# Adaptive-LayerNorm block: two SwiGLU networks around an RG-LRU and convolution mixer

A Trainium2 kernel in Tile, and a series of changes to it. Each change is traced through the code, then its result is given.

The kernel runs a feed-forward network, a mixer with recurrent and convolution branches, and a second feed-forward network over 512 tokens of width 1024, with conditioned layer norms between them. Weights stream through two `raw` slots and are split into a high and a low F32R part by `hi` and `lo`, and each product is three matmuls into PSUM; some feed-forward blocks use a seven-product Strassen scheme over half-token quadrants. Vector, scalar and GpSimd instructions work on tiles of the shared 14-slot `pairs` pool, and slower work is spread out through `defer`, `later` and a credit that `background` spends. Semaphores and slots are derived from the tiles that each instruction reads and writes, so the order in which the code issues instructions fixes which value each reader gets.

## The inputs

The reference program's inputs, by name, type and shape:

~~~text
x: float32 [1, 512, 1024]
c: float32 [1, 1024]
ada_w: float32 [1024, 9216]
ada_b: float32 [9216]
ffn1_w_gate: float32 [1024, 2816]
ffn1_w_up: float32 [1024, 2816]
ffn1_w_down: float32 [2816, 1024]
ln1_g: float32 [1024]
ln1_b: float32 [1024]
w_in: float32 [1024, 6144]
rnn_conv_w: float32 [4, 1024]
rnn_conv_b: float32 [1024]
rglru_w_r: float32 [8, 128, 128]
rglru_b_r: float32 [1024]
rglru_w_i: float32 [8, 128, 128]
rglru_b_i: float32 [1024]
rglru_lambda: float32 [1024]
rnn_w_proj: float32 [1024, 1024]
conf_dw_w: float32 [31, 1024]
conf_dw_b: float32 [1024]
conf_ln_g: float32 [1024]
conf_ln_b: float32 [1024]
conf_w_proj: float32 [1024, 1024]
mix_w_out: float32 [1024, 1024]
ln2_g: float32 [1024]
ln2_b: float32 [1024]
ffn2_w_gate: float32 [1024, 2816]
ffn2_w_up: float32 [1024, 2816]
ffn2_w_down: float32 [2816, 1024]
ln3_g: float32 [1024]
ln3_b: float32 [1024]
~~~

## The kernel

This version passes the check below. Parts that the changes do not touch are left out, as marked.

~~~python
from contextlib import ExitStack
import numpy as np
import concourse.bacc as bacc
import concourse.bass as bass
import concourse.tile as tile
from concourse import mybir
from concourse.bass_utils import run_bass_kernel_spmd
F32 = mybir.dt.float32
F32R = mybir.dt.float32r
AF = mybir.ActivationFunctionType
ALU = mybir.AluOpType
P = 128
T = 512
HT = 256
D = 1024
KC = D // P
ALPHA = 2.0 ** 0.25
EPS = 1e-5
NTAP = 31
PARTS = [(0, 8), (8, 6), (14, 8)]
NPAIR = 14
NSPLIT = 6
TAP = 0.66
LC_MEAN, LC_SUMS = 7, 2
HALVES = (slice(0, HT), slice(HT, T))
FULL = slice(0, T)
_VECS = [
    ("ada_b", 9), ("ln1_g", 1), ("ln1_b", 1), ("rnn_conv_w", 4), ("rnn_conv_b", 1),
    ("rglru_b_r", 1), ("rglru_b_i", 1), ("rglru_lambda", 1),
    ("conf_dw_w", NTAP), ("conf_dw_b", 1), ("conf_ln_g", 1), ("conf_ln_b", 1),
    ("ln2_g", 1), ("ln2_b", 1), ("ln3_g", 1), ("ln3_b", 1),
]
_OFF = {}
_n = 0
for _name, _rows in _VECS:
    _OFF[_name] = _n
    _n += _rows * KC
NFIRST = _OFF["ln1_g"]
IDENT0 = _n
NPRM = _n + P
SH1, SC1, G1, SH2, SC2, G2, SH3, SC3, G3 = range(9)
ADA = [(m, k) for m in (G1, SC2, SH2, G2, SC3, SH3, G3) for k in range(KC)]
STRASSEN = (1024, 1024, 1024, 512)
HI_AHEAD, LO_AHEAD = 4, 3
class Body:
    def __init__(self, ctx, tc, d, stream):
        self.tc, self.nc, self.d = tc, tc.nc, d
        nc = self.nc
        pool = lambda name, bufs, **kw: ctx.enter_context(tc.tile_pool(name=name, bufs=bufs, **kw))
        self.const = pool("const", 1)
        self.pairs = pool("pairs", NPAIR)
        self.rawp = pool("raw", 2)
        self.hip = pool("whi", NSPLIT)
        self.lop = pool("wlo", NSPLIT)
        self.tiny = pool("tiny", 2)
        psum = bass.MemoryType.PSUM
        self.mmp = pool("mm", 6, space=psum)
        self.stp = pool("st", 2, space=psum)
        c = lambda name, shape, dt=F32: self.const.tile(shape, dt, name=name)
        self.sc = self.pair("silu_c")
        self.row = self.pair("row")[0:1]
        nc.sync.dma_start(out=self.row, in_=d["c"].rearrange("p (a b) -> p a b", a=2))
        self.prm = c("prm", [P, NPRM])
        self.ident = self.prm[:, IDENT0 : IDENT0 + P]
        self.ones = c("ones", [P, P])
        nc.vector.memset(self.ones, 1.0)
        self.inv_d = c("inv_d", [P, P])
        nc.vector.memset(self.inv_d, 1.0 / D)
        self.inv_2c = c("inv_2c", [P, P], F32R)
        nc.vector.memset(self.inv_2c.bitcast(F32), 1.0 / (2 * P))
# ... lines 71 to 94 left out
    def vec(self, name, row=0):
        o = _OFF[name] + row * KC
        return self.prm[:, o : o + KC]
    def col(self, name, k, row=0):
        o = _OFF[name] + row * KC + k
        return self.prm[:, o : o + 1]
    def modv(self, j):
        return self.mod[:, j * KC : (j + 1) * KC]
    def new_drv(self):
        i = self.ndrv
        self.ndrv += 1
        return self.drv[:, i * KC : (i + 1) * KC]
    def pair(self, name):
        return self.pairs.tile([P, 2, T], F32, tag="p", name=name)
    def bank(self, name):
        return self.mmp.tile([P, T], F32, tag="mm", name=name)
    def stat(self, name):
        return self.stp.tile([P, T], F32, tag="st", name=name)
    def hi(self, out, src):
        self.nc.scalar.copy(out=out, in_=src)
    def lo(self, out, src, hi, engine=None):
        (engine or self.nc.vector).tensor_tensor(out=out, in0=src, in1=hi.bitcast(F32), op=ALU.subtract)
    def defer(self, slots, fn):
        self.due.setdefault(self.time + slots, []).append(fn)
# ... lines 119 to 127 left out
    def checkpoint(self):
# ... lines 129 to 134 left out
        self.background()
    def later(self, cost, fn):
        self.back.append((cost, fn))
    def until(self, condition):
        self.back.append((None, condition))
    def background(self):
        self.credit = min(self.credit, 0.0) + self.budget / 2
        while self.credit > 0 and self.conv_step():
            pass
        if self.waiting or self.active:
            return
        while self.back and self.credit > 0:
            cost, fn = self.back[0]
            if cost is None and not fn():
                return
            self.back.pop(0)
            if cost is not None:
                self.credit -= cost
                fn()
    def drain(self):
        while self.back or self.due or self.waiting or self.active or self.quick:
            self.budget = 1e9
            self.checkpoint()
            self.time += 1
            for fn in self.due.pop(self.time, ()):
                fn()
        self.budget = 0.0
    def load_to(self, s):
        while len(self.raws) <= min(s, len(self.slabs) - 1):
            j = len(self.raws)
            src, widths = self.slabs[j]
            raw = self.rawp.tile([P, 2048], F32, tag="raw", name=f"raw{j}")
# ... lines 167 to 172 left out
    def is_strassen(self, i):
        return i < len(self.units) and self.slabs[self.units[i][0]][1] is STRASSEN
# ... lines 175 to 197 left out
    def hi_to(self, i):
        while len(self.his) <= min(i, len(self.units) - 1):
# ... lines 200 to 202 left out
            t = self.hip.tile([P, 1024], F32R, tag="hi", name=f"whi{j}")
            self.hi(t[:, :n], self.source(j))
            self.his.append(t)
    def lo_to(self, i):
        self.hi_to(i)
        while len(self.los) <= min(i, len(self.units) - 1):
            j = len(self.los)
            s, o, n = self.units[j]
            t = self.lop.tile([P, 1024], F32R, tag="lo", name=f"wlo{j}")
            self.lo(t[:, :n], self.source(j), self.his[j][:, :n], self.lo_engine)
            self.los.append(t)
    def unit(self):
        self.slot()
        return self.take()
    def take(self):
        i = self.cur
        self.cur += 1
        self.lo_to(i)
        return self.his[i], self.los[i]
    def mm(self, ps, w, x, first, last, more=False):
        t = self.nc.tensor
        t.matmul(ps, lhsT=w[0], rhs=x[0], start=first, stop=False, skip_group_check=more)
        t.matmul(ps, lhsT=w[0], rhs=x[1], start=False, stop=False, skip_group_check=more)
        t.matmul(ps, lhsT=w[1], rhs=x[0], start=False, stop=last, skip_group_check=more)
    def chunk_mm(self, ps, w, x, k, n, cols=FULL):
        b = slice(k * P, (k + 1) * P)
        self.mm(ps[:, cols], (w[0][:, b], w[1][:, b]), (x[0][:, k, cols], x[1][:, k, cols]), k == 0, k == n - 1)
    def group(self, ps, w, x, n=KC, cols=FULL):
        for k in range(n):
            if k == n // 2 and cols is FULL:
                self.checkpoint()
            self.chunk_mm(ps, w, x, k, n, cols)
    def forms(self, at, gg=None, bb=None):
        v, X = self.nc.vector, self.X
        f, self.T4 = {}, {}
        def quadrant(p, h):
            t = f[p, h] = self.pair(f"q{p}{h}").rearrange("p a (b c) -> p (a b) c", b=2)
            if gg is None:
                hi, lo = (x[:, p::2, HALVES[h]] for x in self.U)
                v.tensor_tensor(out=t, in0=hi.bitcast(F32), in1=lo.bitcast(F32), op=ALU.add)
                return
            for m in range(4):
                k = 2 * m + p
                x, a, b = X[:, k, HALVES[h]], gg[:, k : k + 1], bb[:, k : k + 1]
                if p == h:
                    v.tensor_scalar(out=t[:, m, :], in0=x, scalar1=a, scalar2=b, op0=ALU.mult, op1=ALU.add)
                else:
                    self.nc.scalar.activation(out=t[:, m, :], in_=x, func=AF.Identity, scale=a, bias=b)
        def split(n, src):
            hi, lo = (self.pair(f"T{n}{x}").bitcast(F32R).rearrange("p a (b c) -> p (a b) c", b=2) for x in "hl")
            self.T4[n] = hi, lo
            self.hi(hi, src)
            return lambda: self.lo(lo, src, hi)
        def sub(out, a, b):
            v.tensor_tensor(out=out, in0=a, in1=b, op=ALU.subtract)
        lows = {}
        def one():
            sub(f[0, 0], f[0, 1], f[0, 0])
            quadrant(1, 1)
        def two():
            lows[1] = split(1, f[0, 0])
            quadrant(1, 0)
            sub(f[0, 1], f[1, 1], f[0, 1])
            sub(f[1, 1], f[1, 1], f[0, 0])
        def three():
            lows[2] = split(2, f[1, 1])
            lows[3] = split(3, f[0, 1])
            lows[1]()
            sub(f[1, 0], f[1, 0], f[1, 1])
        def four():
            lows[4] = split(4, f[1, 0])
            lows[2]()
            lows[3]()
        quadrant(0, 1)
        quadrant(0, 0)
        for n, fn in enumerate((one, two, three, four, lambda: lows[4]())):
            self.defer(at + n, fn)
    def tick(self):
        self.time += 1
        for fn in self.due.pop(self.time, ()):
            fn()
    def strassen(self, j, before, lead):
# ... lines 285 to 288 left out
        u, w = self.his[i : i + 4], self.los[i : i + 4]
        b, c, a = (self.bank(n)[:, :HT] for n in ("sb", "sc", "sa"))
        t = self.pair(f"sn{j}")
        p1, d1, p5, d2 = t[:, 0, :HT], t[:, 0, HT:], t[:, 1, :HT], t[:, 1, HT:]
        def quad(p, h):
            return [(self.U[0][:, 2 * k + p, HALVES[h]], self.U[1][:, 2 * k + p, HALVES[h]]) for k in range(4)]
        def form(n):
            return [(self.T4[n][0][:, k, :], self.T4[n][1][:, k, :]) for k in range(4)]
        def product(ps, q, half, x, first=False):
            for k in range(4):
                o = slice(half * T + k * P, half * T + (k + 1) * P)
                self.mm(ps, (u[q][:, o], w[q][:, o]), x[k], first and k == 0, k == 3, not first)
        def ahead(n, lo=False):
            if i + 4 + n < len(self.units):
                (self.lo_to if lo else self.hi_to)(i + 4 + n)
        def sums(half):
            if self.is_strassen(i + 4):
                self.sums_to(self.units[i + 4][0], half)
        before = [lambda: None] * (4 - len(before)) + list(before)
        self.tick()
        product(b, 0, 0, quad(0, 0), first=True)
        lead()
        sums(0)
        ahead(0)
        product(c, 1, 0, form(1), first=True)
        s.copy(out=p1, in_=b)
        before.pop(0)()
        ahead(0, True)
        product(b, 1, 1, form(2))
        s.copy(out=p5, in_=c)
        before.pop(0)()
        sums(1)
        product(a, 0, 1, quad(1, 0), first=True)
        s.copy(out=d1, in_=b)
        ahead(1)
        before.pop(0)()
        self.tick()
        product(b, 2, 0, form(3))
        v.tensor_tensor(out=p1, in0=a, in1=p1, op=ALU.add)
        ahead(1, True)
        product(c, 2, 1, quad(1, 1))
        s.copy(out=d2, in_=b)
        before.pop(0)()
        ahead(2)
        product(b, 3, 0, form(4))
        v.tensor_tensor(out=d2, in0=p5, in1=d2, op=ALU.add)
        v.tensor_tensor(out=d1, in0=c, in1=d1, op=ALU.add)
        ahead(2, True)
        ahead(3)
        ahead(3, True)
        h = t[:, 0, :]
        hi = self.H[0][:, j, :]
        def silu():
            s.activation(out=h, in_=h, func=AF.Silu)
        def mult():
            v.tensor_tensor(out=p1, in0=b, in1=p1, op=ALU.mult)
            v.tensor_tensor(out=d1, in0=d2, in1=d1, op=ALU.mult)
        return silu, mult, lambda: self.hi(hi, h), lambda: self.lo(self.H[1][:, j, :], h, hi)
    def ada_sum(self, raw, j):
        self.nc.vector.scalar_tensor_tensor(out=raw, in0=raw, scalar=1.0, in1=self.sc, op0=ALU.mult, op1=ALU.mult,
                                            accum_out=self.mod[:, j : j + 1])
    def ada_queue(self):
        raws = []
        def load():
            if len(raws) < len(ADA):
                m, k = ADA[len(raws)]
                raws.append(self.pair(f"ada{m}_{k}").rearrange("p a b -> p (a b)"))
                self.nc.sync.dma_start(out=raws[-1], in_=self.d["ada"][m, k])
        def step(i):
            m, k = ADA[i]
            self.ada_sum(raws[i], m * KC + k)
            load()
            if k == 0 and i:
                bias(ADA[i - 1][0])
        def bias(m):
            self.nc.vector.tensor_tensor(out=self.modv(m), in0=self.modv(m), in1=self.vec("ada_b", m), op=ALU.add)
        for _ in range(4):
            load()
        for i in range(len(ADA)):
            self.later(1.14, lambda i=i: step(i))
        self.later(0.0, lambda: bias(ADA[-1][0]))
    def gate_col(self, g, weight):
        v = self.new_drv()
        self.nc.vector.tensor_scalar(out=v, in0=self.modv(g), scalar1=1.0, scalar2=weight, op0=ALU.add, op1=ALU.mult)
        return v
    def affine_cols(self, g, b, sc, sh):
        v = self.nc.vector
        gg, bb, ag, ab = (self.new_drv() for _ in range(4))
        v.scalar_tensor_tensor(out=gg, in0=self.modv(sc), scalar=1.0, in1=self.vec(g), op0=ALU.add, op1=ALU.mult)
        v.scalar_tensor_tensor(out=bb, in0=self.modv(sc), scalar=1.0, in1=self.vec(b), op0=ALU.add, op1=ALU.mult)
        v.tensor_tensor(out=bb, in0=bb, in1=self.modv(sh), op=ALU.add)
        v.tensor_scalar(out=ag, in0=self.vec(g), scalar1=ALPHA, scalar2=None, op0=ALU.mult)
        v.tensor_scalar(out=ab, in0=self.vec(b), scalar1=ALPHA, scalar2=None, op0=ALU.mult)
        return gg, bb, ag, ab
    def scale_residual(self, ag, ab, at=0):
        def one(m):
            x = self.X[:, m, :]
            self.nc.gpsimd.tensor_scalar(out=x, in0=x, scalar1=ag[:, m : m + 1], scalar2=ab[:, m : m + 1],
                                         op0=ALU.mult, op1=ALU.add)
        for m in range(KC):
            self.defer(at + m + 1, lambda m=m: one(m))
    def token_means(self, ps, srcs, n):
        nb = n // P
        for j, src in enumerate(srcs):
            for i in range(nb):
                self.nc.tensor.matmul(ps[:, j * nb + i : j * nb + i + 1], lhsT=src[:, i * P : (i + 1) * P],
                                      rhs=self.inv_d[:, 0:1], start=True, stop=True)
    def deviation(self, nm, sq, mean):
        v = self.nc.vector
        nb = sq.shape[1]
        tl = lambda n: self.tiny.tile([P, nb], F32, tag=n, name=f"{nm}_{n}")
        va, y = tl("va"), tl("y")
        if mean is None:
            v.tensor_scalar(out=va, in0=sq, scalar1=EPS, scalar2=None, op0=ALU.add)
        else:
            w = tl("w")
            v.tensor_copy(out=w, in_=mean)
            v.tensor_tensor(out=w, in0=w, in1=w, op=ALU.mult)
            v.tensor_tensor(out=va, in0=sq, in1=w, op=ALU.subtract)
            v.tensor_scalar(out=va, in0=va, scalar1=0.0, scalar2=EPS, op0=ALU.max, op1=ALU.add)
        self.nc.gpsimd.tensor_tensor(out=y, in0=va, in1=self.half[:, :nb], op=ALU.pow)
        return y
# ... lines 411 to 421 left out
    def over(row, n):
        return row.unsqueeze(1).broadcast_to([P, n, row.shape[1]])
    def tail(self, name, x, g, cuts):
# ... lines 425 to 431 left out
        class Tail:
            def product(self_, h, i):
                self.group(banks[i], units[i], x, KC, cuts[h])
            def residual(self_, h, i):
                c, m = cuts[h], 4 + i
                v.scalar_tensor_tensor(out=X[:, m, c], in0=banks[i][:, c], scalar=g[:, m : m + 1], in1=X[:, m, c],
                                       op0=ALU.mult, op1=ALU.add)
            def square(self_, h, p):
                sq = st[h][p] = self.pair(f"{name}_sq{h}{p}")[:, :, : size[h]]
                nc.scalar.activation(out=sq, in_=X[:, 2 * p : 2 * p + 2, cuts[h]], func=AF.Square)
            def sums(self_, h, p):
                c = cuts[h]
                v.tensor_tensor(out=s2[:, :, c], in0=s2[:, :, c], in1=X[:, 2 * p : 2 * p + 2, c], op=ALU.add)
                v.tensor_tensor(out=q2[:, :, c], in0=q2[:, :, c], in1=st[h][p], op=ALU.add)
# ... lines 446 to 456 left out
            def stats_before(self_, h):
                n, t, nb = size[h], st[h]["t"], size[h] // P
                st[h]["mu"] = self.stat(f"{name}_mean{h}")[:, :n]
                st[h]["rs"] = self.bank(f"{name}_rs{h}")[:, :n]
                tok = st[h]["tok"] = self.bank(f"{name}_tok{h}")
                self.token_means(tok, [t[:, 0, :], t[:, 1, :]], n)
                nc.tensor.matmul(st[h]["mu"], lhsT=self.inv_d, rhs=t[:, 0, :n], start=True, stop=False)
            def stats_last(self_, h, meanwhile):
                m, n, nb, tok = KC - 1, size[h], size[h] // P, st[h]["tok"]
                xs = X[:, m, cuts[h]]
                sq = self.pair(f"{name}_sq{h}{m}")[:, 0, :n]
                nc.scalar.activation(out=sq, in_=xs, func=AF.Square)
                tl = lambda n: self.tiny.tile([P, nb], F32, tag=n, name=f"{name}_{n}")
                em, eq = tl("em"), tl("eq")
                v.tensor_copy(out=em, in_=tok[:, 0:nb])
                v.tensor_scalar(out=eq, in0=tok[:, nb : 2 * nb], scalar1=EPS, scalar2=None, op0=ALU.add)
                meanwhile()
                w, va, y = tl("w"), tl("va"), tl("y")
                self.token_means(tok[:, 2 * nb :], [xs, sq], n)
                nc.tensor.matmul(st[h]["mu"], lhsT=self.inv_d, rhs=xs, start=False, stop=True)
                v.tensor_tensor(out=w, in0=tok[:, 2 * nb : 3 * nb], in1=em, op=ALU.add)
                v.tensor_tensor(out=w, in0=w, in1=w, op=ALU.mult)
                v.tensor_tensor(out=w, in0=eq, in1=w, op=ALU.subtract)
                for i in range(nb):
                    c = slice(i, i + 1)
                    v.tensor_scalar(out=va[:, c], in0=tok[:, 3 * nb + i : 3 * nb + i + 1], scalar1=w[:, c],
                                    scalar2=EPS, op0=ALU.add, op1=ALU.max)
                nc.gpsimd.tensor_tensor(out=y, in0=va, in1=self.half[:, :nb], op=ALU.pow)
                st[h]["y"] = y
            def share(self_, h):
                t = st[h]["mus"] = self.pair(f"{name}_mus{h}")[:, 0, : size[h]]
                nc.scalar.copy(out=t, in_=st[h]["mu"])
            def sub_pool(self_, h, p):
                xs = X[:, 2 * p : 2 * p + 2, cuts[h]]
                nc.gpsimd.tensor_tensor(out=xs, in0=xs, in1=self.over(st[h]["mus"], 2), op=ALU.subtract)
            def stats(self_, h):
                n, t = size[h], st[h]["t"]
                st[h]["mu"] = self.stat(f"{name}_mean{h}")[:, :n]
                st[h]["rs"] = self.bank(f"{name}_rs{h}")[:, :n]
                self.token_means(st[h]["rs"], [t[:, 0, :], t[:, 1, :]], n)
                nc.tensor.matmul(st[h]["mu"], lhsT=self.inv_d, rhs=t[:, 0, :n], start=True, stop=True)
            def power(self_, h):
                nb, ps = size[h] // P, st[h]["rs"]
                st[h]["y"] = self.deviation(f"{name}{h}", ps[:, nb : 2 * nb], ps[:, 0:nb])
            def diagonal(self_, h):
                st[h]["dg"] = self.diagonals(f"{name}{h}", st[h]["y"], scalar=True)
            def broadcast(self_, h):
                nc.tensor.matmul(st[h]["rs"], lhsT=self.ones, rhs=st[h]["dg"], start=True, stop=True)
            def sub(self_, h, p):
                xs = X[:, 2 * p : 2 * p + 2, cuts[h]]
                v.tensor_tensor(out=xs, in0=xs, in1=self.over(st[h]["mu"], 2), op=ALU.subtract)
            def mul_pool(self_, h, p):
                r = self.pair(f"{name}_rss{h}")[:, 0, : size[h]]
                v.tensor_copy(out=r, in_=st[h]["rs"])
                xs = X[:, 2 * p : 2 * p + 2, cuts[h]]
                nc.gpsimd.tensor_tensor(out=xs, in0=xs, in1=self.over(r, 2), op=ALU.mult)
            def mul(self_, h, p):
                xs = X[:, 2 * p : 2 * p + 2, cuts[h]]
                v.tensor_tensor(out=xs, in0=xs, in1=self.over(st[h]["rs"], 2), op=ALU.mult)
        return Tail()
    def boundary(self, name, x, g, cc):
        nc, X, U = self.nc, self.X, self.U
        gg, bb = cc[:2]
        t = self.tail(name, x, g, HALVES)
        fs = {}
        def scaled(out, h, m):
            k = slice(m, m + 1)
            nc.scalar.activation(out=out, in_=X[:, m, HALVES[h]], func=AF.Identity, scale=gg[:, k], bias=bb[:, k])
        def hi(h, p):
            for m in (2 * p, 2 * p + 1):
                scaled(U[0][:, m, HALVES[h]], h, m)
        def full(h, p, fast=False):
            f = fs[h, p] = self.pair(f"{name}_uf{h}{p}")[:, :, :HT]
# ... lines 530 to 537 left out
        def lo(h, p):
            pr = slice(2 * p, 2 * p + 2)
            self.lo(U[1][:, pr, HALVES[h]], fs[h, p], U[0][:, pr, HALVES[h]])
        def head(h, *ks):
            for k in ks:
                for b, w in zip(hb, units):
                    self.chunk_mm(b, w, U, k, KC, HALVES[h])
# ... lines 545 to 607 left out
        hi(1, 0)
        full(1, 0, True)
        t.mul(1, 1)
        lo(1, 0)
# ... lines 612 to 630 left out
        return hb
    def finish(self, name, x, g):
        nc, X = self.nc, self.X
        v = nc.vector
        t = self.tail(name, x, g, HALVES)
        def out(h, p, engines):
            for m, e in zip((2 * p, 2 * p + 1), engines):
                xs, a, b = X[:, m, HALVES[h]], self.col("ln3_g", m), self.col("ln3_b", m)
                if e is nc.scalar:
                    e.activation(out=xs, in_=xs, func=AF.Identity, scale=a, bias=b)
                else:
                    e.tensor_scalar(out=xs, in0=xs, scalar1=a, scalar2=b, op0=ALU.mult, op1=ALU.add)
            ms = slice(2 * p, 2 * p + 2)
            nc.sync.dma_start(out=self.d["out"][:, ms, HALVES[h]], in_=X[:, ms, HALVES[h]])
        act, pool = nc.scalar, nc.gpsimd
        for i in range(4):
            t.product(0, i)
            t.residual(0, i)
            if i % 2:
                t.square(0, 2 + i // 2)
                t.sums(0, 2 + i // 2)
        t.combine(0)
        t.product(1, 0)
        t.stats(0)
        t.residual(1, 0)
        t.power(0)
# ... lines 657 to 666 left out
        t.mul(0, 0)
        out(0, 0, (act, act))
        t.mul(0, 1)
        out(0, 1, (act, act))
        t.sums(1, 2)
        t.product(1, 2)
# ... lines 673 to 675 left out
        t.mul(0, 2)
        out(0, 2, (act, pool))
        t.product(1, 3)
        t.stats_before(1)
        t.residual(1, 3)
        t.stats_last(1, lambda: t.mul(0, 3))
        t.share(1)
        out(0, 3, (act, act))
        t.diagonal(1)
        for p in range(3):
            t.sub(1, p)
        t.sub_pool(1, 3)
        t.broadcast(1)
        t.mul_pool(1, 3)
        t.mul(1, 0)
        t.mul(1, 1)
        out(1, 0, (act, act))
        out(1, 1, (act, act))
        t.mul(1, 2)
        out(1, 2, (act, v))
        out(1, 3, (act, pool))
    def ln_front(self, name, x, g):
        nc, X = self.nc, self.X
        v = nc.vector
        for m in range(4):
            w = self.unit()
            ps = self.bank("y")
            self.group(ps, w, x)
            if m == 3:
                self.lo_to(self.cur + 3)
            if m == 2:
                st = self.stat(name + "_shift")
                nc.tensor.matmul(st, lhsT=self.inv_2c, rhs=r, start=True, stop=True)
            v.scalar_tensor_tensor(out=X[:, m, :], in0=ps, scalar=g[:, m : m + 1], in1=X[:, m, :], op0=ALU.mult, op1=ALU.add)
            if m == 1:
                r = self.pair(name + "_r").bitcast(F32R)[:, 0, :]
                v.tensor_tensor(out=r, in0=X[:, 0, :], in1=X[:, 1, :], op=ALU.add)
            if m == 2:
                for h in range(2):
                    xs = X[:, 4 * h : 4 * h + 4, :]
                    v.tensor_tensor(out=xs, in0=xs, in1=self.over(st, 4), op=ALU.subtract)
        q = self.ln_q2 = self.pair(name + "_q2")
        s = self.ln_s2 = self.pair(name + "_s2")
        q1 = self.pair(name + "_q1")
        nc.scalar.activation(out=q, in_=X[:, 0:2, :], func=AF.Square)
        nc.scalar.activation(out=q1, in_=X[:, 2:4, :], func=AF.Square)
        v.tensor_tensor(out=s, in0=X[:, 0:2, :], in1=X[:, 2:4, :], op=ALU.add)
        v.tensor_tensor(out=q, in0=q, in1=q1, op=ALU.add)
    def swiglu(self, pg, pu, j):
        h = self.swiglu_begin(pg, j)
        return lambda: self.swiglu_end(h, pu, j)
    def swiglu_begin(self, pg, j):
        h = self.pair(f"h{j}")[:, 0, :]
        self.nc.scalar.activation(out=h, in_=pg, func=AF.Silu)
        return h
    def swiglu_steps(self, h, pu, j):
        hi = self.H[0][:, j, :]
        return (lambda: self.nc.vector.tensor_tensor(out=h, in0=pu, in1=h, op=ALU.mult), lambda: self.hi(hi, h),
                lambda: self.lo(self.H[1][:, j, :], h, hi))
    def swiglu_end(self, h, pu, j):
        mult, hi, lo = self.swiglu_steps(h, pu, j)
        mult()
        hi()
        self.defer(1, lo)
    def ffn(self, name, first, gcol, forms=None):
        nc, X = self.nc, self.X
        for p, (f0, nf) in enumerate(PARTS):
            left, lead = (), lambda: None
            for f in range(f0, f0 + nf):
                if f < first:
                    continue
                if self.is_strassen(self.cur):
                    left, lead = self.strassen(f - f0, left, lead), lambda: None
                    continue
                pg, pu = self.bank("g"), self.bank("u")
                self.group(pg, self.unit(), self.U)
                h = self.swiglu_begin(pg, f - f0)
                self.group(pu, self.unit(), self.U)
                if self.is_strassen(self.cur):
                    lead, *left = self.swiglu_steps(h, pu, f - f0)
                else:
                    self.swiglu_end(h, pu, f - f0)
            for fn in left:
                fn()
            if p + 1 == forms:
                self.forms(1)
            if p == 0:
                g = gcol()
            if p == len(PARTS) - 1:
                self.ln_front(name, self.H, g)
                return g
            for m in range(KC):
                ps = self.bank("y")
                self.group(ps, self.unit(), self.H, nf)
                nc.vector.scalar_tensor_tensor(out=X[:, m, :], in0=ps, scalar=g[:, m : m + 1], in1=X[:, m, :],
                                               op0=ALU.mult, op1=ALU.add)
    def startup(self):
        nc, X = self.nc, self.X
        v = nc.vector
        ps = [self.bank(f"st{i}") for i in range(6)] + [self.stat(f"st{i}") for i in range(2)]
        ada, raws, w, uf = {}, {}, {}, {}
        def load_ada(k, m):
            r = ada[k, m] = self.pair(f"ada{m}_{k}").rearrange("p a b -> p (a b)")
            nc.sync.dma_start(out=r, in_=self.d["ada"][m, k])
        def load_x(k):
            nc.sync.dma_start(out=X[:, k, :], in_=self.d["xT"][k])
        def load_w(k, c0=0, c1=2 * T):
            if k % 2 == 0 and c0 == 0:
                raws[k // 2] = self.rawp.tile([P, 2048], F32, tag="raw", name=f"straw{k}")
            r = raws[k // 2][:, k % 2 * 1024 : (k % 2 + 1) * 1024]
            nc.sync.dma_start(out=r[:, c0:c1], in_=self.d["start"][k, :, c0:c1])
            if c1 < 2 * T:
                return
            w[k] = (self.hip.tile([P, 1024], F32R, tag="hi", name=f"sthi{k}"),
                    self.lop.tile([P, 1024], F32R, tag="lo", name=f"stlo{k}"), r)
        def total(k, m):
            j = m * KC + k
            self.ada_sum(ada.pop((k, m)), j)
            c, b = self.mod[:, j : j + 1], self.col("ada_b", k, m)
            if m == SC1:
                v.scalar_tensor_tensor(out=c, in0=c, scalar=1.0, in1=b, op0=ALU.add, op1=ALU.add)
            else:
                v.tensor_tensor(out=c, in0=c, in1=b, op=ALU.add)
        def scaled(k):
            s, h = (self.mod[:, m * KC + k : m * KC + k + 1] for m in (SC1, SH1))
            uf[k] = self.pair(f"uf{k}")[:, 0, :]
            for o in (self.U[0][:, k, :], uf[k]):
                nc.scalar.activation(out=o, in_=X[:, k, :], func=AF.Identity, scale=s, bias=h)
        def low(k):
            self.lo(self.U[1][:, k, :], uf.pop(k), self.U[0][:, k, :])
        def mm(k, a, b, banks=range(8)):
            for i in banks:
                nc.tensor.matmul(ps[i], lhsT=w[k][a][:, i * P : (i + 1) * P], rhs=self.U[b][:, k, :],
                                 start=k == 0 and (a, b) == (0, 0), stop=k == KC - 1 and (a, b) == (1, 0))
        def load(k):
            load_ada(k, SC1)
            load_ada(k, SH1)
            load_x(k)
            load_w(k)
# ... lines 815 to 867 left out
    def conv(self, c, glu):
        self.waiting.append((c, glu))
# ... lines 870 to 876 left out
    def conv_step(self):
        while self.waiting and len(self.active) < 2:
            self.conv_begin()
        if not self.active:
# ... lines 881 to 885 left out
        if a in self.active:
            self.conv_end(a)
            while self.waiting and len(self.active) < 2:
                self.conv_begin()
        live = [a for a in self.active if a[3] < NTAP - 1]
# ... lines 891 to 913 left out
    def conv_out(self, c):
        p = c // 2
        if self.CV[p] is None:
            self.CV[p] = self.pair(f"CV{p}")
        return self.CV[p][:, c % 2, :]
# ... lines 919 to 929 left out
        def fold(t):
            v.tensor_tensor(out=t[:, 0, :], in0=t[:, 0, :], in1=t[:, 1, :], op=ALU.add)
        def mean():
            st["mu"] = self.stat("lc_mu")
            nc.tensor.matmul(st["mu"], lhsT=self.inv_d, rhs=self.lc_sum[:, 0, :], start=True, stop=True)
# ... lines 935 to 938 left out
        def centre(p):
            self.lo_engine = v
            v.tensor_tensor(out=CV[p], in0=CV[p], in1=self.over(st["mu"], 2), op=ALU.subtract)
        def square(p):
            st[f"q{p}"] = self.pair(f"lc_q{p}")
            nc.scalar.activation(out=st[f"q{p}"], in_=CV[p], func=AF.Square)
        def gather(p):
            v.tensor_tensor(out=st["q0"], in0=st["q0"], in1=st[f"q{p}"], op=ALU.add)
# ... lines 947 to 955 left out
        def sums():
            st["tok"] = self.stat("lc_tok")
            self.token_means(st["tok"], [st["q0"][:, 0, :]], T)
# ... lines 959 to 962 left out
            def bc():
                st["rs"] = self.stat("lc_rs")
                nc.tensor.matmul(st["rs"], lhsT=self.ones, rhs=st["dg"], start=True, stop=True)
# ... lines 966 to 968 left out
        def scale(p):
            v.tensor_tensor(out=CV[p], in0=CV[p], in1=self.over(st["rs"], 2), op=ALU.mult)
        def silu(p):
            for j in range(2):
                m = 2 * p + j
                x = CV[p][:, j, :]
                nc.scalar.activation(out=x, in_=x, func=AF.Silu, scale=self.col("conf_ln_g", m), bias=self.col("conf_ln_b", m))
        def split(p):
            hi = self.U[0][:, 2 * p : 2 * p + 2, :]
            self.hi(hi, CV[p])
            return lambda: self.lo(self.U[1][:, 2 * p : 2 * p + 2, :], CV[p], hi)
# ... lines 980 to 990 left out
    def softplus_cols(self):
        v, s = self.nc.vector, self.nc.scalar
        lam = self.vec("rglru_lambda")
        sp, nsp, e, z, z2, q = (self.new_drv() for _ in range(6))
        def begin():
            s.activation(out=e, in_=lam, func=AF.Abs)
            s.activation(out=e, in_=e, func=AF.Exp, scale=-1.0)
            v.memset(q, 1.0 / 17)
        def ratio():
            v.tensor_scalar(out=z2, in0=e, scalar1=2.0, scalar2=None, op0=ALU.add)
            v.reciprocal(out=z2, in_=z2)
            v.tensor_tensor(out=z, in0=e, in1=z2, op=ALU.mult)
            v.tensor_tensor(out=z2, in0=z, in1=z, op=ALU.mult)
        def term(n):
            v.tensor_tensor(out=q, in0=q, in1=z2, op=ALU.mult)
            v.tensor_scalar(out=q, in0=q, scalar1=1.0 / n, scalar2=None, op0=ALU.add)
        def end():
            v.scalar_tensor_tensor(out=q, in0=q, scalar=2.0, in1=z, op0=ALU.mult, op1=ALU.mult)
            v.tensor_scalar(out=z, in0=lam, scalar1=-1.0, scalar2=0.0, op0=ALU.mult, op1=ALU.max)
            v.tensor_tensor(out=q, in0=q, in1=z, op=ALU.add)
            v.tensor_scalar(out=sp, in0=q, scalar1=8.0, scalar2=None, op0=ALU.mult)
            v.tensor_scalar(out=nsp, in0=q, scalar1=-8.0, scalar2=None, op0=ALU.mult)
        self.later(1.0, begin)
        self.later(1.0, ratio)
        for n in range(15, 0, -2):
            self.later(0.5, lambda n=n: term(n))
        self.later(1.0, end)
        return sp, nsp
    def rglru(self, mp, xc, gg, rg, sp, nsp):
        nc = self.nc
        v, s = nc.vector, nc.scalar
# ... lines 1022 to 1034 left out
        def gated():
            v.tensor_tensor(out=xc, in0=xc, in1=i_, op=ALU.mult)
# ... lines 1037 to 1041 left out
        def power():
            v.scalar_tensor_tensor(out=th, in0=i_, scalar=1.0, in1=th, op0=ALU.add, op1=ALU.mult)
        def root():
            s.activation(out=th, in_=th, func=AF.Sqrt)
            self.quick.append((1, scan))
# ... lines 1047 to 1051 left out
        def out():
            v.tensor_tensor(out=i_, in0=i_, in1=gg, op=ALU.mult)
        for n, fn in enumerate((gated, decay, power, root, out, lambda: self.hi(hi, i_), lambda: self.lo(lo, i_, hi))):
            self.defer(n + 1, fn)
    def mixer(self, hb, g, cols):
# ... lines 1057 to 1059 left out
        gl = {}
        def glu(c, pb=None, pa=None):
            if c % 2 == 0:
                gl[0] = self.pair(f"glu{c}")
# ... lines 1064 to 1080 left out
        for mp in range(4):
            xc, gg = self.pair(f"xc{mp}"), self.pair(f"gg{mp}")
            for j in range(2):
# ... lines 1084 to 1089 left out
                for tap in (2, 1, 0):
# ... lines 1091 to 1093 left out
                    self.conv_step()
            pr = slice(2 * mp, 2 * mp + 2)
            hi, lo = self.H[0][:, pr, :], self.H[1][:, pr, :]
            self.hi(hi, xc)
# ... lines 1098 to 1102 left out
            for j in range(2):
                s.activation(out=gg[:, j, :], in_=pg[j], func=AF.Gelu_apprx_tanh)
            self.defer(2, lambda mp=mp, xc=xc, gg=gg, w=self.take(): self.rglru(mp, xc, gg, w, sp, nsp))
        gates_done = [False]
        self.conv_norm(lambda: gates_done[0])
        self.budget = 4.8
        both = []
        for name in ("ma", "sb"):
            gates = [self.pair(f"{name}{p}") for p in range(4)]
            both.append(gates)
            for m in range(KC):
                ps = self.bank("gate")
                self.group(ps, self.unit(), self.U)
                s.activation(out=gates[m // 2][:, m % 2, :], in_=ps, func=AF.Sigmoid)
        ma, sb = both
        gates_done[0] = True
        for m in range(KC):
            ps = self.bank("ya")
            self.group(ps, self.unit(), self.H)
            t = ma[m // 2][:, m % 2, :]
            v.tensor_tensor(out=t, in0=ps, in1=t, op=ALU.mult)
        self.drain()
        self.lo_engine = nc.vector
        for m in range(KC):
            ps = self.bank("yb")
            self.group(ps, self.unit(), self.U)
            t = sb[m // 2][:, m % 2, :]
            v.tensor_tensor(out=t, in0=ps, in1=t, op=ALU.mult)
            v.tensor_tensor(out=t, in0=t, in1=ma[m // 2][:, m % 2, :], op=ALU.add)
            hi = self.H[0][:, m, :]
            self.hi(hi, t)
            self.defer(1, lambda m=m, t=t, hi=hi: self.lo(self.H[1][:, m, :], t, hi))
        self.ln_front("l2", self.H, g)
    def run(self):
        nc, d, X = self.nc, self.d, self.X
        self.startup()
        self.ada_queue()
        self.softplus = self.softplus_cols()
        self.budget = 2.5
        g1 = self.ffn("l1", 4, lambda: self.gate_col(G1, 0.5), 2)
        self.drain()
        c2 = self.affine_cols("ln1_g", "ln1_b", SC2, SH2)
        hb = self.boundary("l1", self.H, g1, c2)
        g2 = self.gate_col(G2, 1.0)
        self.mixer(hb, g2, c2)
        c3 = self.affine_cols("ln2_g", "ln2_b", SC3, SH3)
        self.budget = 0.0
        hb = self.boundary("l2", self.H, g2, c3)
        self.forms(1, *c3[:2])
        ends = [self.swiglu(hb[2 * i], hb[2 * i + 1], i) for i in range(2)]
        for e in ends:
            e()
        self.scale_residual(*c3[2:], 4)
        g3 = self.ffn("l3", 2, lambda: self.gate_col(G3, 0.5))
        self.finish("l3", self.H, g3)
def _offsets(widths):
    return [(sum(widths[:i]), n) for i, n in enumerate(widths)]
def _unit(w, j, k0=0, kn=KC):
    a = w.reshape(-1, P, w.shape[1])[k0 : k0 + kn, :, j * P : (j + 1) * P]
    return a.transpose(1, 0, 2).reshape(P, -1)
def _layout(i):
# ... lines 1164 to 1167 left out
    out["c"] = i["c"].reshape(1, D)
    out["ada"] = i["ada_w"].T.reshape(9, KC, P, D)
    wide, six, rg, order = [], [], [], []
    def slab(*units):
        a = np.concatenate(units, axis=1)
        n = units[0].shape[1]
        to = six if n == 6 * P else wide
        order.append(("six" if n == 6 * P else "wide", len(to), [n] * len(units)))
        to.append(a)
    def both(w, k0=0, kn=KC, blocks=range(KC)):
        b = list(blocks)
        for j in range(0, len(b), 2):
            slab(_unit(w, b[j], k0, kn), _unit(w, b[j + 1], k0, kn))
    def ffn(n, first, seven=D):
        wg, wu, wd = (i[f"ffn{n}_w_{s}"] for s in ("gate", "up", "down"))
        for f0, nf in PARTS:
            for f in range(max(f0, first), f0 + nf):
                if f < seven:
                    slab(_unit(wg, f), _unit(wu, f))
                    continue
                a = [_unit(w, f).reshape(P, 4, 2, P) for w in (wg, wu)]
                order.append(("wide", len(wide), STRASSEN))
                wide.append(np.concatenate([x[:, :, q].reshape(P, T) for x in a for q in range(2)], axis=1))
            both(wd, f0, nf)
    wg, wu = i["ffn1_w_gate"], i["ffn1_w_up"]
    out["start"] = np.concatenate([wg[:, : 4 * P], wu[:, : 4 * P]], axis=1).reshape(KC, P, 8 * P)
    ffn(1, 4, PARTS[2][0])
    xr, gr, ca, cb, ga, gb = (i["w_in"][:, n * D : (n + 1) * D] for n in range(6))
    for c in range(4):
        slab(_unit(cb, c), _unit(ca, c))
    wr, wi = i["rglru_w_r"], i["rglru_w_i"]
    for mp in range(4):
        both(xr, blocks=(2 * mp, 2 * mp + 1))
        slab(_unit(cb, 4 + mp), _unit(ca, 4 + mp))
        both(gr, blocks=(2 * mp, 2 * mp + 1))
        order.append(("rg", mp, [4 * P]))
        rg.append(np.concatenate([w[2 * mp + j] for w in (wr, wi) for j in range(2)], axis=1))
    both(ga)
    both(gb)
    both(i["rnn_w_proj"])
    both(i["conf_w_proj"])
    both(i["mix_w_out"])
    ffn(2, 0, 4)
    out["wide"], out["six"], out["rg"] = np.stack(wide), np.stack(six), np.stack(rg)
    return {n: np.ascontiguousarray(a) for n, a in out.items()}, order
def kernel(**inputs):
    arrays, order = _layout({n: np.asarray(a) for n, a in inputs.items()})
    nc = bacc.Bacc("TRN2", target_bir_lowering=False, num_devices=1)
    d = {n: nc.dram_tensor(f"in_{n}", a.shape, mybir.dt.from_np(a.dtype), kind="ExternalInput").ap()
         for n, a in arrays.items()}
    d["out"] = nc.dram_tensor("out_y", (P, KC, T), F32, kind="ExternalOutput").ap()
# ... lines 1219 to 1225 left out
~~~

## The check

Each version is built for the chip and then run in the instruction-level simulator with its race detector on. The run must end, and the outputs must be finite and agree with the reference within bounds. A version can fail by a data race (a PSUM bank conflict among them), a semaphore race, a deadlock, NaN or inf, wrong values, a read of memory that it has not written, or a refusal by the build. The simulator fills memory that was never written with NaN and refuses most reads of bytes that still belong to an earlier tile. Tile gives a tile its slot at its first write; tiles of one tag take their slots in the order in which the code first writes them, while other ready work may be reordered; a deadlock over slots is found when the kernel is built.

## Change 1, to the kernel above

~~~diff
--- before.py
+++ after.py
@@ -22,6 +22,7 @@
 NSPLIT = 6
 TAP = 0.66
 LC_MEAN, LC_SUMS = 7, 2
+SEVEN, SUMS = 0.6, (1.4, 2.2, 2.5)
 HALVES = (slice(0, HT), slice(HT, T))
 FULL = slice(0, T)
 _VECS = [
@@ -39,7 +40,7 @@
 IDENT0 = _n
 NPRM = _n + P
 SH1, SC1, G1, SH2, SC2, G2, SH3, SC3, G3 = range(9)
-ADA = [(m, k) for m in (G1, SC2, SH2, G2, SC3, SH3, G3) for k in range(KC)]
+ADA = [[(m, k) for m in ms for k in range(KC)] for ms in ((G1, SC2, SH2, G2), (SC3, SH3, G3))]
 STRASSEN = (1024, 1024, 1024, 512)
 HI_AHEAD, LO_AHEAD = 4, 3
 class Body:
@@ -249,7 +250,10 @@
                 else:
                     self.nc.scalar.activation(out=t[:, m, :], in_=x, func=AF.Identity, scale=a, bias=b)
         def split(n, src):
-            hi, lo = (self.pair(f"T{n}{x}").bitcast(F32R).rearrange("p a (b c) -> p (a b) c", b=2) for x in "hl")
+            if n == 1 and gg is None:
+                hi, lo = (x[:, 0::2, HALVES[1]] for x in self.U)
+            else:
+                hi, lo = (self.pair(f"T{n}{x}").bitcast(F32R).rearrange("p a (b c) -> p (a b) c", b=2) for x in "hl")
             self.T4[n] = hi, lo
             self.hi(hi, src)
             return lambda: self.lo(lo, src, hi)
@@ -318,6 +322,7 @@
         s.copy(out=p5, in_=c)
         before.pop(0)()
         sums(1)
+        self.background()
         product(a, 0, 1, quad(1, 0), first=True)
         s.copy(out=d1, in_=b)
         ahead(1)
@@ -336,6 +341,7 @@
         ahead(2, True)
         ahead(3)
         ahead(3, True)
+        self.background()
         h = t[:, 0, :]
         hi = self.H[0][:, j, :]
         def silu():
@@ -347,26 +353,25 @@
     def ada_sum(self, raw, j):
         self.nc.vector.scalar_tensor_tensor(out=raw, in0=raw, scalar=1.0, in1=self.sc, op0=ALU.mult, op1=ALU.mult,
                                             accum_out=self.mod[:, j : j + 1])
-    def ada_queue(self):
+    def ada_queue(self, blocks):
         raws = []
         def load():
-            if len(raws) < len(ADA):
-                m, k = ADA[len(raws)]
+            if len(raws) < len(blocks):
+                m, k = blocks[len(raws)]
                 raws.append(self.pair(f"ada{m}_{k}").rearrange("p a b -> p (a b)"))
-                self.nc.sync.dma_start(out=raws[-1], in_=self.d["ada"][m, k])
+                self.nc.gpsimd.dma_start(out=raws[-1], in_=self.d["ada"][m, k])
         def step(i):
-            m, k = ADA[i]
+            m, k = blocks[i]
             self.ada_sum(raws[i], m * KC + k)
             load()
-            if k == 0 and i:
-                bias(ADA[i - 1][0])
+            if k == KC - 1:
+                bias(m)
         def bias(m):
             self.nc.vector.tensor_tensor(out=self.modv(m), in0=self.modv(m), in1=self.vec("ada_b", m), op=ALU.add)
-        for _ in range(4):
+        for _ in range(3):
             load()
-        for i in range(len(ADA)):
+        for i in range(len(blocks)):
             self.later(1.14, lambda i=i: step(i))
-        self.later(0.0, lambda: bias(ADA[-1][0]))
     def gate_col(self, g, weight):
         v = self.new_drv()
         self.nc.vector.tensor_scalar(out=v, in0=self.modv(g), scalar1=1.0, scalar2=weight, op0=ALU.add, op1=ALU.mult)
@@ -745,6 +750,7 @@
                 if f < first:
                     continue
                 if self.is_strassen(self.cur):
+                    self.budget = SEVEN * bool(self.budget)
                     left, lead = self.strassen(f - f0, left, lead), lambda: None
                     continue
                 pg, pu = self.bank("g"), self.bank("u")
@@ -759,6 +765,8 @@
                 fn()
             if p + 1 == forms:
                 self.forms(1)
+            if self.budget:
+                self.budget = SUMS[p]
             if p == 0:
                 g = gcol()
             if p == len(PARTS) - 1:
@@ -1123,6 +1131,11 @@
             v.tensor_tensor(out=t, in0=ps, in1=t, op=ALU.mult)
         self.drain()
         self.lo_engine = nc.vector
+        self.sc = self.pair("silu_c2").rearrange("p a b -> p (a b)")
+        nc.gpsimd.dma_start(out=self.sc, in_=self.d["c"].broadcast_to([P, D]))
+        s.activation(out=self.sc, in_=self.sc, func=AF.Silu)
+        self.ada_queue(ADA[1])
+        self.budget = 2.4
         for m in range(KC):
             ps = self.bank("yb")
             self.group(ps, self.unit(), self.U)
@@ -1136,15 +1149,16 @@
     def run(self):
         nc, d, X = self.nc, self.d, self.X
         self.startup()
-        self.ada_queue()
+        self.ada_queue(ADA[0])
         self.softplus = self.softplus_cols()
         self.budget = 2.5
-        g1 = self.ffn("l1", 4, lambda: self.gate_col(G1, 0.5), 2)
+        g1 = self.ffn("l1", 4, lambda: self.gate_col(G1, 0.5), 1)
         self.drain()
         c2 = self.affine_cols("ln1_g", "ln1_b", SC2, SH2)
         hb = self.boundary("l1", self.H, g1, c2)
         g2 = self.gate_col(G2, 1.0)
         self.mixer(hb, g2, c2)
+        self.drain()
         c3 = self.affine_cols("ln2_g", "ln2_b", SC3, SH3)
         self.budget = 0.0
         hb = self.boundary("l2", self.H, g2, c3)
@@ -1191,7 +1205,7 @@
             both(wd, f0, nf)
     wg, wu = i["ffn1_w_gate"], i["ffn1_w_up"]
     out["start"] = np.concatenate([wg[:, : 4 * P], wu[:, : 4 * P]], axis=1).reshape(KC, P, 8 * P)
-    ffn(1, 4, PARTS[2][0])
+    ffn(1, 4, PARTS[1][0])
     xr, gr, ca, cb, ga, gb = (i["w_in"][:, n * D : (n + 1) * D] for n in range(6))
     for c in range(4):
         slab(_unit(cb, c), _unit(ca, c))
~~~

The change runs every FFN1 block of the second and third parts through `strassen`, splits the `ADA` queue into two runs paced by `self.budget`, and keeps form 1 in part of `U`. Two things are to be checked: whether nothing reads `U[:, 0::2, HALVES[1]]` as activations after `split(1, ...)` overwrites it, and whether the `pairs` tiles live at once, `T4` and `ada` included, fit `NPAIR` slots.

`strassen` reads `U` through `quad(0, 0)`, `quad(1, 0)` and `quad(1, 1)`; even chunks of the second token half are in none of its direct operands. `_layout` now emits `STRASSEN` slabs from block 8, so the full-width gate and up groups left in FFN1 are those of blocks 4 to 7, issued before `self.forms(1)` is called. `quadrant(0, 1)` reads the old bytes inside `forms`, ahead of the deferred `two` that calls `split(1, f[0, 0])`. Afterwards FFN1 reads that region only as `form(1)`; down projections and `ln_front` read `self.H`.

In FFN1's later parts `pairs` holds `silu_c`, six `T4` tiles for forms 2 to 4, two `sn` tiles, since a block's last four steps run inside the next, two `sum` tiles of the next block's weights, and three `ada` tiles, since `step` loads one only after reading one. That is 14 of 14. While forms are built, four `q` tiles replace `sn` and the `sum` tiles: at most 14. In the `yb` loop `silu_c2`, three `ada`, four `ma` and four `sb` make 12, after `drain` has issued the last `CV` readers. Every tile finds a slot.

Verdict: it passes the check.

Result: the version passed the check.

## Change 2, on top of change 1

~~~diff
--- before.py
+++ after.py
@@ -1158,7 +1158,6 @@
         hb = self.boundary("l1", self.H, g1, c2)
         g2 = self.gate_col(G2, 1.0)
         self.mixer(hb, g2, c2)
-        self.drain()
         c3 = self.affine_cols("ln2_g", "ln2_b", SC3, SH3)
         self.budget = 0.0
         hb = self.boundary("l2", self.H, g2, c3)
@@ -1205,7 +1204,7 @@
             both(wd, f0, nf)
     wg, wu = i["ffn1_w_gate"], i["ffn1_w_up"]
     out["start"] = np.concatenate([wg[:, : 4 * P], wu[:, : 4 * P]], axis=1).reshape(KC, P, 8 * P)
-    ffn(1, 4, PARTS[1][0])
+    ffn(1, 4, PARTS[2][0])
     xr, gr, ca, cb, ga, gb = (i["w_in"][:, n * D : (n + 1) * D] for n in range(6))
     for c in range(4):
         slab(_unit(cb, c), _unit(ca, c))
~~~

The change drops the `drain` after `mixer` and lays FFN1's second part out as ordinary gate and up units again. Two things are to be checked: whether the `SC3` and `SH3` columns of `self.mod` are complete when `affine_cols` reads them, and whether `U[:, 0::2, HALVES[1]]` holds the activations whenever a `group` of FFN1's second part reads it.

`ADA[1]` lists `SC3` and `SH3` first, so `affine_cols` needs sixteen of its 24 entries. Without the `drain`, paced `background` calls in the `yb` loop and `ln_front` must issue them. A missed entry would leave the NaN fill in its column; this reader stands downstream of FFN1.

Blocks 8 to 13 are ordinary units again, so `ffn` runs `self.group(pg, self.unit(), self.U)` and its `pu` twin over `FULL`. `run` still passes 1 for `forms`, so `self.forms(1)` is called when part 0's gate and up blocks are done. `one` turns `f[0, 0]` into `f[0, 1]` minus `f[0, 0]`; `two`, due after two slots, copies that into `U[0][:, 0::2, HALVES[1]]`. Eight down-projection units follow before block 8. The version it starts from reads `form(4)`, due after four slots, behind those eight units and two ticks, so `two` has fired.

Twelve groups therefore read differences of activations in place of chunks 0, 2, 4 and 6 of tokens 256 to 511. Finite, wrong sums pass through `H` into `X`.

Verdict: it gives wrong values.

Result: the version gave wrong values.

~~~text
output 0 (1, 512, 1024): relative error 8.412e-02 (under 2e-2 is asked for); farthest at (0, 448, 538): -4.426463603973389 for -6.0807366371154785
~~~

## Change 3, on top of change 1

~~~diff
--- before.py
+++ after.py
@@ -750,7 +750,6 @@
                 if f < first:
                     continue
                 if self.is_strassen(self.cur):
-                    self.budget = SEVEN * bool(self.budget)
                     left, lead = self.strassen(f - f0, left, lead), lambda: None
                     continue
                 pg, pu = self.bank("g"), self.bank("u")
@@ -765,8 +764,6 @@
                 fn()
             if p + 1 == forms:
                 self.forms(1)
-            if self.budget:
-                self.budget = SUMS[p]
             if p == 0:
                 g = gcol()
             if p == len(PARTS) - 1:
~~~

The change removes both updates of `self.budget` inside `ffn`, so FFN1 keeps the 2.5 set in `run` throughout. Two things are to be checked: whether the `ada` tiles that `background` allocates at this pace always find a `pairs` slot beside `T4` and the `sn` tiles, and whether the `G1` columns of `self.mod` are complete when `gate_col` reads them.

`ada_queue` opens with three loads, and `step` calls `load()` only after `ada_sum` has read `raws[i]`. Pace moves loads in time but leaves at most three `ada` tiles with readers to come. Beside them in a Strassen part stand `silu_c`, six tiles of forms 2 to 4, since form 1 lies in `U`, two `sn` tiles, since a block's `silu`, `mult`, `hi` and `lo` run inside the next, and two `sum` tiles of the next block's weights: at most 14 of 14. While forms are built, four `q` tiles replace `sn` and the `sum` tiles, at most 14. A load that waits for a slot waits on readers already issued.

`G1` heads `ADA[0]`: eight entries of 1.14, ahead of the softplus work in `self.back`. `gcol` runs when part 0's gate and up blocks are done, after eight groups for blocks 4 to 7, each calling `checkpoint` at `k == n // 2`. A call adds 1.25. From zero, the first call issues two entries and ends at -1.03; each later one issues at least one, so at least nine are issued before `gcol`. The eighth entry has `k == KC - 1`, so its `bias` is issued too. `gate_col` reads complete columns.

Verdict: it passes the check.

Result: the version passed the check.

## Change 4, on top of change 1

~~~diff
--- before.py
+++ after.py
@@ -341,7 +341,6 @@
         ahead(2, True)
         ahead(3)
         ahead(3, True)
-        self.background()
         h = t[:, 0, :]
         hi = self.H[0][:, j, :]
         def silu():
~~~

The change removes the second of the two `self.background()` calls in `strassen`, so each Strassen block advances the queued work once. Two things are to be checked: whether every entry of `self.back` is issued before `affine_cols` reads the `SC2` and `SH2` columns of `self.mod`, and whether the new order of first writes in `pairs` leaves each tile a slot.

`run` calls `self.drain()` directly after `ffn`, and `affine_cols("ln1_g", "ln1_b", SC2, SH2)` follows it. `drain` repeats while `self.back` is not empty and sets `self.budget` to 1e9, so one `background` call has 5e8 of credit. The whole queue costs 36.48 for 32 `ADA[0]` entries and 7.0 for eleven softplus entries. Whatever the Strassen blocks leave is issued there, each `bias` included, ahead of the reads of `SC2` and `SH2`. `G1` is read by `gate_col` in part 0, before FFN1's first Strassen block, so the removed call does not touch it.

`load()` follows the `ada_sum` in `step`, so at most three `ada` tiles have readers to come at any moment, however late the steps fall. In a Strassen part they share `pairs` with `silu_c`, six `T4` tiles, two `sn` tiles and two `sum` tiles of the next block's weights: 14 of 14. Steps that slip into `ln_front` or `drain` meet fewer: the `T4` and `sn` readers are all issued by then, and `r`, `q`, `q1` and `s` with `silu_c` and three `ada` make 8. Each first write gets a slot.

Verdict: it passes the check.

Result: the version passed the check.
